# A change to a kernel

A Trainium2 kernel in Tile. Each change is traced through the code before it is run; then its result is given, and at the end why.

## The inputs

From the reference program:

~~~python
D_MODEL = 2048
BATCH = 1
SEQ = 512
DEPTH = 1
GDN_HEADS = 8
GDN_DK = 128
GDN_DV = 128
GDN_CONV = 4
GDN_CHUNK = 64
GDN_QK = GDN_HEADS * GDN_DK
GDN_V = GDN_HEADS * GDN_DV
GDN_CONV_CH = 2 * GDN_QK + GDN_V
SWA_HEADS = 16
SWA_KV_HEADS = 4
SWA_HEAD_DIM = 64
SWA_WINDOW = 128
SWA_BLOCK = 128
SWA_Q = SWA_HEADS * SWA_HEAD_DIM
SWA_KV = SWA_KV_HEADS * SWA_HEAD_DIM
REL_BUCKETS = 32
REL_MAX_DIST = 128
EPS = 1e-6
IN_SPLITS = (GDN_QK, GDN_QK, GDN_V, GDN_V, GDN_HEADS, GDN_HEADS,
             SWA_Q, SWA_KV, SWA_KV, SWA_Q, D_MODEL, D_MODEL)
IN_COLS = sum(IN_SPLITS)
kernel_name = "hybrid_gdn_swa_gated_merge_block"
_first_inputs = setup_inputs
_narrow_inputs = setup_inputs
~~~

The reference program's inputs, by name, type and shape:

~~~text
x: float32 [1, 512, 2048]
c: float32 [1, 2048]
w_ada: float32 [1, 2048, 6144]
b_ada: float32 [1, 6144]
norm_gain: float32 [1, 2048]
w_in: float32 [1, 2048, 10768]
conv_w: float32 [1, 4, 3072]
a_log: float32 [1, 8]
dt_bias: float32 [1, 8]
gdn_norm_gain: float32 [1, 128]
q_norm_gain: float32 [1, 64]
k_norm_gain: float32 [1, 64]
sinks: float32 [1, 16]
rel_bias: float32 [32, 16]
w_branch_gdn: float32 [1, 1024, 2048]
w_branch_swa: float32 [1, 1024, 2048]
w_out: float32 [1, 2048, 2048]
~~~

## The kernel

This version passes the check below. Parts that the changes do not touch are left out, as marked.

~~~python
from contextlib import ExitStack
import concourse.bass as bass
import concourse.tile as tile
from concourse import mybir
from concourse._compat import with_exitstack
F32 = mybir.dt.float32
F32R = mybir.dt.float32r
I32 = mybir.dt.int32
AF = mybir.ActivationFunctionType
ALU = mybir.AluOpType
AX = mybir.AxisListType
PSUM = bass.MemoryType.PSUM
DRAM = bass.MemoryType.DRAM
P = 128
T = 512
NT = T // P
D = 2048
KT = D // P
GH = 8
SH = 16
KVH = 4
HD = 64
EPS = 1e-6
QA, KA, VA, ZA, BA = 0, 1024, 2048, 3072, 4096
QB, KB, ZB, GLA, GLB = 4112, 5136, 5648, 6672, 8720
NEG = -1e30
NS4, NS2 = 22, 6
PXU = 6
NORM = {2: (0, 1), 3: (2, 3)}
LATE, EARLY, LAG = 44, 1, 2
WAIT, WAIT2, SOLVE = 3, 4, (1300.0, 1300.0)
POOL = ((0, 84),)
STAGES = ((0, 2), (2, 2), (4, 2), (6, 2), (8, 2), (10, 2), (12, 4))
ADA = ["VAVAVAVV", "AVAVAVVV", "AVAVAVAV"]
@with_exitstack
def tile_hybrid_block(
    ctx: ExitStack,
    tc: tile.TileContext,
    x, c, w_ada, b_ada, norm_gain, w_in, conv_w, a_log, dt_bias, gdn_norm_gain,
    q_norm_gain, k_norm_gain, sinks, rel_bias, w_branch_gdn, w_branch_swa, w_out,
    cst, out,
):
    nc = tc.nc
    V, S, G, TE, SY = nc.vector, nc.scalar, nc.gpsimd, nc.tensor, nc.sync
    x, out = x[0], out[0]
    w_ada, w_in, w_out = w_ada[0], w_in[0], w_out[0]
    w_bg, w_bs = w_branch_gdn[0], w_branch_swa[0]
    kp = ctx.enter_context(tc.tile_pool(name="kp", bufs=1))
    hp = ctx.enter_context(tc.tile_pool(name="hp", bufs=1))
    wp = ctx.enter_context(tc.tile_pool(name="wp", bufs=3))
    sp = ctx.enter_context(tc.tile_pool(name="sp", bufs=1))
    tp = ctx.enter_context(tc.tile_pool(name="tp", bufs=2))
    pa = ctx.enter_context(tc.tile_pool(name="pa", bufs=4, space=PSUM))
    pq = ctx.enter_context(tc.tile_pool(name="pq", bufs=4, space=PSUM))
    dp = ctx.enter_context(tc.tile_pool(name="dp", bufs=1, space=DRAM))
    ctx.enter_context(tc.manual_schedule())
    uid = [0]
    def nm(s):
        uid[0] += 1
        return f"{s}_{uid[0]}"
    def s4(name, dt=F32):
        return sp.tile([P, 1024], dt, tag="s4", name=nm(name), bufs=NS4)
    def s2(name, dt=F32):
        return sp.tile([P, 512], dt, tag="s2", name=nm(name), bufs=NS2)
    def hslot(q, w, name, dt=F32):
        return hp.tile([P, 4, 512], dt, tag=f"h{q}{('hi', 'lo')[w]}", name=nm(name))
    def small(name, n, bufs=2):
        return tp.tile([P, n], F32, tag=f"{name}", name=nm(name), bufs=bufs)
    def side(name):
        return pq.tile([P, 512], F32, tag="side", name=nm(name))
    def acc(name):
        return pa.tile([P, 512], F32, tag="acc", name=nm(name))
    def v3(t, a):
        return t.rearrange("p (a n) -> p a n", a=a)
    def flat(t):
        return t.rearrange("p a n -> p (a n)")
    def bc(t, n):
        return t.unsqueeze(len(t.shape)).broadcast_to([*t.shape, n])
    vecs = v3(s4("vecs")[:, 0:256], 2)
    V.memset(vecs, 0.0)
    cs = kp.tile([P, 640], F32, name="cs")
# ... lines 82 to 87 left out
    S.dma_start(cs[:, 128:640], cst[:, 128:640])
    ident = cs[:, 0:128]
    uincl = cs[:, 128:256]
    alow = cs[:, 256:384]
    ones = cs[:, 384:512]
    onehot = cs[0:32, 512:640]
    one = kp.tile([P, 1], F32, name="one")
    V.memset(one, 1.0)
    xt = [[None, None] for _ in range(NT)]
    for hf in range(2):
        for t in range(NT):
            if hf == 0:
                if t % 2 == 0:
                    x2 = v3(flat(hslot(2, t // 2, "x2")), 2)
                xx = x2[:, t % 2]
            else:
                xx = s4("x")
            SY.dma_start(xx, x[t * P:(t + 1) * P, hf * 1024:(hf + 1) * 1024])
            xt[t][hf] = xx
    xss = kp.tile([P, 2, NT], F32, name="xss")
    junk = s4("junk")
    def square(hf, t):
        S.activation(junk, xt[t][hf], AF.Square, accum_out=xss[:, hf, t:t + 1])
    for t in range(NT):
        square(0, t)
    rows = kp.tile([P, 32], F32, name="rows")
    relb = kp.tile([32, 16], F32, name="relb")
    gkrow = kp.tile([P, HD], F32, name="gkrow")
    krow = s2("krow")[:, 0:HD]
    wab = s4("wab")
    V.memset(wab[:, KT * 16:KT * 16 + 96], 0.0)
    def late_loads():
        SY.dma_start(rows[:, 0:8], a_log.broadcast_to([P, 8]))
        SY.dma_start(rows[:, 8:16], dt_bias.broadcast_to([P, 8]))
        SY.dma_start(rows[:, 16:32], sinks.broadcast_to([P, 16]))
        SY.dma_start(relb, rel_bias)
        SY.dma_start(gkrow, q_norm_gain.broadcast_to([P, HD]))
        SY.dma_start(krow, k_norm_gain.broadcast_to([P, HD]))
        SY.dma_start(v3(wab[:, 0:KT * 16], KT), w_in[:, BA:BA + 16].rearrange("(a p) n -> p a n", p=P))
    cols = kp.tile([P, 2, P], F32, name="cols")
    ps = side("ps_cols")
    for i in range(2):
        TE.transpose(ps[:, i * P:(i + 1) * P], vecs[:, i], ident)
    V.tensor_copy(flat(cols), ps[:, 0:256])
    gains = cols[:, 0, 16:32]
    cw = cols[:, 1]
    ghalf = kp.tile([P, 1], F32, name="ghalf")
    def sigmoid(o, xin, tmp):
        V.tensor_scalar(tmp, xin, -1.0, 87.0, op0=ALU.mult, op1=ALU.min)
        S.activation(tmp, tmp, AF.Exp)
        V.tensor_scalar(tmp, tmp, 1.0, None, op0=ALU.add)
        V.reciprocal(o, tmp)
    cc = kp.tile([P, 2, 16], F32, name="cc")
    sigmoid(cc[:, 0], cols[:, 0, 0:16], cc[:, 1])
    V.tensor_tensor(cc[:, 0], cc[:, 0], cols[:, 0, 0:16], op=ALU.mult)
    ccol = cc[:, 0]
    def rsqrt(o, xin, n, scale, eps):
        v = small("rs_v", n)
        t = small("rs_t", n)
        V.tensor_scalar(v, xin, float(scale), float(eps), op0=ALU.mult, op1=ALU.add)
        V.tensor_scalar(t.bitcast(I32), v.bitcast(I32), 1, None, op0=ALU.logical_shift_right)
        V.tensor_scalar(o.bitcast(I32), t.bitcast(I32), -1, 0x5F3759DF, op0=ALU.mult, op1=ALU.add)
        for _ in range(3):
            V.tensor_tensor(t, o, o, op=ALU.mult)
            V.scalar_tensor_tensor(t, t, -0.5, v, op0=ALU.mult, op1=ALU.mult)
            V.scalar_tensor_tensor(o, t, 1.5, o, op0=ALU.add, op1=ALU.mult)
    def split(hi, lo, src, E=V):
        S.copy(hi, src)
        E.tensor_tensor(lo, src, hi.bitcast(F32), op=ALU.subtract)
    def mm3(o, whi, wlo, mhi, mlo, start, stop):
        TE.matmul(o, lhsT=whi, rhs=mhi, start=start, stop=False)
        TE.matmul(o, lhsT=whi, rhs=mlo, start=False, stop=False)
        TE.matmul(o, lhsT=wlo, rhs=mhi, start=False, stop=stop)
    units, halves = [], []
    raws, casts = {}, {}
    lanes = []
    def unit(src, a):
        units.append((src, a))
        return len(units) - 1
    def half(u, view, mm, after=None):
        halves.append((u, view, mm, after))
    def before(s, f):
        u, view, mm, after = halves[s]
        def g(hi, lo):
            f()
            mm(hi, lo)
        halves[s] = (u, view, g, after)
    def by_rows(a, hf):
        return lambda raw: v3(raw, a)[:, hf * (a // 2):(hf + 1) * (a // 2)]
    def by_cols(a, hf):
        n = 512 // a
        return lambda raw: v3(raw, a)[:, :, hf * n:(hf + 1) * n]
    def w_dma(u):
        if u < len(units):
            src, a = units[u]
            raws[u] = wp.tile([P, 1024], F32, tag="wraw", name=nm("wraw"), bufs=3)
            SY.dma_start(v3(raws[u], a), src.rearrange("(a p) n -> p a n", p=P))
    def w_cast(s):
        if s < len(halves):
            u, view = halves[s][:2]
            hi = wp.tile([P, 512], F32R, tag="whi", name=nm("whi"), bufs=4)
            lo = wp.tile([P, 512], F32R, tag="wlo", name=nm("wlo"), bufs=4)
            src = view(raws[u])
            hi, lo = v3(hi, src.shape[1]), v3(lo, src.shape[1])
            split(hi, lo, src, G if any(a <= s < b for a, b in POOL) else V)
            casts[s] = (hi, lo)
    ndma = [0]
    def run(n):
        for _ in range(n):
            s = run.s
            run.s += 1
            while ndma[0] < len(units) and ndma[0] <= halves[min(s + 3, len(halves) - 1)][0] + 1:
                w_dma(ndma[0])
                ndma[0] += 1
            w_cast(s + 2)
            for l_ in list(lanes):
                if next(l_, l_) is l_:
                    lanes.remove(l_)
            u, hf, mm, after = halves[s]
            mm(*casts.pop(s))
            if after:
                after()
    run.s = 0
    cons, rel, hot = [], [], []
    def consumer():
        while True:
            while rel:
                rel.pop(0)()
            if hot:
                hot.pop(0)()
            if cons:
                cons.pop(0)()
            yield
    hhi, hlo = [None] * 4, [None] * 4
    AB = kp.tile([P, 2, KT], F32, name="AB")
    ada_v = w_ada.rearrange("(a p) (s n) -> p a s n", p=P, s=3)
    NP = 64
    wada = {}
    def ada_dma(p):
        if p >= NP:
            return
        j, u = divmod(p, 8)
        if p < 40 and u < 4:
            if u % 2 == 0:
                ada_dma.w2 = v3(flat(hslot(1 if j == 1 else 3, u // 2, "wada")), 2)
            w = ada_dma.w2[:, u % 2]
        else:
            w = s4("wada")
        w = w.rearrange("p (k s n) -> p k s n", k=2, s=2)
        for s_ in range(2):
            SY.dma_start(w[:, :, s_], ada_v[:, 2 * u:2 * u + 2, s_, 256 * j:256 * j + 256])
        wada[p] = w
    def ada_steps():
        for j in range(8):
            who = ADA[min(j, 2)]
            ps = side("ps_mod")
            acc_, px = {}, []
            def add(E, t, col):
                if E == "V":
                    if E in acc_:
                        V.scalar_tensor_tensor(acc_[E], t, col, acc_[E], op0=ALU.mult, op1=ALU.add)
                    else:
                        acc_[E] = v3(s2("accv"), 2)
                        V.tensor_scalar(acc_[E], t, col, None, op0=ALU.mult)
                else:
                    if E not in acc_:
                        acc_[E] = v3(s2("acca"), 2)
                        S.activation(acc_[E], t, AF.Copy, scale=col)
                    else:
                        S.activation(t, t, AF.Copy, scale=col)
                        G.tensor_tensor(acc_[E], acc_[E], t, op=ALU.add)
            for u in range(8):
                w = wada.pop(8 * j + u)
                for i in range(2):
                    add(who[u], w[:, i], ccol[:, 2 * u + i:2 * u + i + 1])
                if j == 0:
                    pass
                elif u > 3:
                    ada_dma(8 * j + u + 8)
                elif u % 2:
                    ada_dma(8 * j + u + 7)
                    ada_dma(8 * j + u + 8)
                if u == PXU:
                    for i in range(2):
                        k = 2 * j + i
                        px.append(side("ps_xT"))
                        hfk, kk = divmod(k * P, 1024)
                        for t in range(NT):
                            TE.transpose(px[i][:, t * P:(t + 1) * P], xt[t][hfk][:, kk:kk + P], ident)
                if j > 0 and u in NORM:
                    for t in NORM[u]:
                        normal(t, 256 * j, 256 * j + 256)
                yield
            sums = [acc_["A"], acc_["V"]] if j == 0 else [acc_["V"]]
            if j > 0:
                V.tensor_tensor(acc_["V"], acc_["V"], acc_["A"], op=ALU.add)
                for _ in range(LAG):
                    yield
            for n, a_ in enumerate(sums):
                for i in range(4):
                    col = 2 * i + n
                    TE.matmul(ps[:, col:col + 1], lhsT=flat(a_)[:, i * P:(i + 1) * P], rhs=one, start=True, stop=True)
            md = small("md", 4)
            V.tensor_reduce(md, ps[:, 0:8].rearrange("p (a n) -> p a n", n=2)[:, :, 0:len(sums)], axis=AX.X, op=ALU.add)
            ks = slice(2 * j, 2 * j + 2)
            V.tensor_tensor(AB[:, :, ks], v3(md, 2), cols[:, 0, 32:64].rearrange("p (w k) -> p w k", w=2)[:, :, ks],
                            op=ALU.add)
            V.scalar_tensor_tensor(AB[:, 1, ks], AB[:, 1, ks], 1.0, gains[:, ks], op0=ALU.add, op1=ALU.mult)
            q, r = divmod(2 * j, 4)
            if r == 0:
                hhi[q] = hslot(q, 0, "hhi", F32R)
                hlo[q] = hslot(q, 1, "hlo", F32R)
            for i in range(2):
                k = 2 * j + i
                a_, b_ = AB[:, 1, k:k + 1], AB[:, 0, k:k + 1]
                hf = s2("hf")
                S.activation(hhi[q][:, r + i], px[i], AF.Identity, scale=a_, bias=b_)
                V.tensor_scalar(hf, px[i], a_, b_, op0=ALU.mult, op1=ALU.add)
                V.tensor_tensor(hlo[q][:, r + i], hf, hhi[q][:, r + i].bitcast(F32), op=ALU.subtract)
            yield
    def th_tile():
        return tp.tile([P, T], F32, tag="th", name=nm("th"), bufs=2)
    def conv_steps(o, src, ct):
        st = {}
        def tap(s):
            wcol = (3 - s) * 24 + ct
            V.scalar_tensor_tensor(st["o"][:, s:], src[:, :T - s], cw[:, wcol:wcol + 1], st["o"][:, s:],
                                   op0=ALU.mult, op1=ALU.add)
        def a():
            st["o"] = o()
            S.activation(st["o"], src, AF.Copy, scale=cw[:, 3 * 24 + ct:3 * 24 + ct + 1])
            tap(1)
            tap(2)
        def b():
            tap(3)
            th = th_tile()
            S.activation(th, st["o"], AF.Tanh, scale=0.5)
            V.scalar_tensor_tensor(st["o"], th, 1.0, st["o"], op0=ALU.add, op1=ALU.mult)
        return [a, b]
    def silu2(o, src):
        th = th_tile()
        S.activation(th, src, AF.Tanh, scale=0.5)
        V.scalar_tensor_tensor(o, th, 1.0, src, op0=ALU.add, op1=ALU.mult)
    zd = dp.tile([4, P, 1024], F32, name="zd")
    oad = dp.tile([8, P, 1024], F32, name="oad")
    tgd = dp.tile([16, P, 1024], F32, name="tgd")
    class Group:
        def __init__(self, g):
            self.g = g
            self.kq, self.vT, self.zs = [None] * 4, [None] * 2, [None] * 2
            order = (KA, QA, ZA, VA)
            self.kinds = (0, 1, 3, 2)
            self.cols = [o + 512 * g + 256 * i for o in order for i in range(2)]
        def dst(self, kind, h):
            if kind == 2:
                if self.vT[h // 2] is None:
                    self.vT[h // 2] = v3(s4("vT"), 2)
                return self.vT[h // 2][:, h % 2]
            if self.kq[h] is None:
                self.kq[h] = v3(s4("kq"), 2)
            return self.kq[h][:, kind]
        def use(self, ci, m, src):
            h, kind = 2 * (ci % 2) + m, self.kinds[ci // 2]
            queue = hot if self.g else cons
            if kind == 3:
                def z():
                    if h % 2 == 0:
                        self.zs[h // 2] = v3(s4("zs"), 2)
                    silu2(self.zs[h // 2][:, h % 2], src)
                def put():
                    SY.dma_start(zd[2 * self.g + h // 2], flat(self.zs[h // 2]))
                queue.extend([z, put] if h % 2 else [z])
            else:
                queue.extend(conv_steps(lambda: self.dst(kind, h), src, self.cols[ci] // P + m))
    def plan_T(w, col, consume, nk=4, tiles=None):
        st = {}
        tiles = tiles or h_tile
        def mm(kq, hf):
            def f(hi, lo):
                if not st:
                    st["ac"] = [acc("acc") for _ in range(2)]
                for m in range(2):
                    ms = slice(m * P, (m + 1) * P)
                    for i in range(2):
                        k = kq * 4 + hf * 2 + i
                        mm3(st["ac"][m], hi[:, i, ms], lo[:, i, ms], *tiles(k), k == 0, k == 4 * nk - 1)
            return f
        def after():
            for m in range(2):
                consume(m, st["ac"][m])
        for kq in range(nk):
            u = unit(w[kq * 512:(kq + 1) * 512, col:col + 256], 4)
            for hf in range(2):
                half(u, by_rows(4, hf), mm(kq, hf), after if kq == nk - 1 and hf == 1 else None)
    def plan_tok(w, col, tile_of, consume, last=False):
        st = {}
        def mm(k):
            def f(hi, lo):
                if not st:
                    while hot:
                        hot.pop(0)()
                    st["ac"] = [acc("acct") for _ in range(NT)]
                st[k] = hi[:, 0], lo[:, 0]
                if last and k == KT - 2:
                    return
                for t in range(NT):
                    tsl = slice(t * P, (t + 1) * P)
                    for k_ in (k - 1, k) if last and k == KT - 1 else (k,):
                        wh, wl = st[k_]
                        sh, sl = (z[:, tsl] for z in tile_of(k_))
                        TE.matmul(st["ac"][t], lhsT=sh, rhs=wh, start=(k_ == 0), stop=False)
                        TE.matmul(st["ac"][t], lhsT=sh, rhs=wl, start=False, stop=False)
                        TE.matmul(st["ac"][t], lhsT=sl, rhs=wh, start=False, stop=(k_ == KT - 1))
                    if k == KT - 1:
                        consume(t, st["ac"][t])
            return f
# ... lines 404 to 407 left out
    def h_tile(k):
        q, r = divmod(k, 4)
        return hhi[q][:, r], hlo[q][:, r]
    g0, g1 = Group(0), Group(1)
    part = {}
    def plan_start():
        last = len(STAGES) - 1
        for si, (k0, nk) in enumerate(STAGES):
            for cp in range(0, 8, 2):
                st = {}
                def mm(ci, ks, st=st, k0=k0, nk=nk):
                    def f(hi, lo):
                        if ci not in st:
                            st[ci] = [acc("acc0") for _ in range(2)]
                        for m in range(2):
                            ms = slice(m * P, (m + 1) * P)
                            for i, k in enumerate(ks):
                                mh_, _ = h_tile(k)
                                TE.matmul(st[ci][m], lhsT=hi[:, i, ms], rhs=mh_, start=(k == k0), stop=False)
                                TE.matmul(st[ci][m], lhsT=lo[:, i, ms], rhs=mh_, start=False, stop=False)
                        for m in range(2):
                            ms = slice(m * P, (m + 1) * P)
                            for i, k in enumerate(ks):
                                _, ml_ = h_tile(k)
                                TE.matmul(st[ci][m], lhsT=hi[:, i, ms], rhs=ml_, start=False,
                                          stop=(k == k0 + nk - 1))
                    return f
                def after(ci, si=si, st=st):
                    def f():
                        def step():
                            if si == 0:
                                part[ci] = v3(s4("part"), 2)
                            for m in range(2):
                                if si == 0:
                                    S.copy(part[ci][:, m], st[ci][m])
                                else:
                                    V.tensor_tensor(part[ci][:, m], st[ci][m], part[ci][:, m], op=ALU.add)
                                if si == last:
                                    g0.use(ci, m, part[ci][:, m])
                        rel.append(step)
                    return f
                ks = slice(k0 * P, (k0 + nk) * P)
                if nk == 2:
                    u = unit(w_in[ks, g0.cols[cp]:g0.cols[cp] + 512], 2)
                    for i in range(2):
                        half(u, by_cols(2, i), mm(cp + i, (k0, k0 + 1)), after(cp + i))
                else:
                    us = [unit(w_in[ks, g0.cols[cp + i]:g0.cols[cp + i] + 256], 4) for i in range(2)]
                    for hf in range(2):
                        for i in range(2):
                            half(us[i], by_rows(4, hf), mm(cp + i, (k0 + 2 * hf, k0 + 2 * hf + 1)),
                                 after(cp + i) if hf else None)
    gv = kp.tile([P, 10, 32], F32, name="gv")
    beta, hbeta, gg, eG, ekd, egl = (gv[:, i] for i in range(6))
    t0, t1, t2, t3 = (gv[:, 6 + i] for i in range(4))
    alr = kp.tile([P, P], F32R, name="alr")
    def hc(t):
        return t.rearrange("p (h c) -> p h c", h=GH)
    def gdn_gates():
        nw = KT * 32
        wabr = s4("wabr", F32R)
        S.copy(wabr[:, nw:nw + 96], wab[:, KT * 16:KT * 16 + 96])
        wab3, wabr3 = v3(wab[:, 0:KT * 16], KT), v3(wabr[:, 0:nw], KT)
        S.copy(wabr3[:, :, 0:16], wab3)
        V.tensor_tensor(wabr3[:, :, 16:32], wab3, wabr3[:, :, 0:16].bitcast(F32), op=ALU.subtract)
        S.copy(alr, alow)
        S.activation(rows[:, 0:8], rows[:, 0:8], AF.Exp)
        yield
        psab = side("ps_ab")
        for k in range(KT):
            q, r = divmod(k, 4)
            ws = wabr[:, 32 * k:32 * k + P]
            TE.matmul(psab, lhsT=ws, rhs=hhi[q][:, r], start=(k == 0), stop=False)
# ... lines 481 to 489 left out
        ab = kp.tile([P, NT, 16], F32, name="ab")
# ... lines 491 to 500 left out
        S.activation(t2, t2, AF.Exp, scale=-1.0)
        V.tensor_scalar(t1, t1, 1.0, None, op0=ALU.add)
        V.reciprocal(beta, t1)
        V.tensor_scalar(hbeta, beta, 0.5, None, op0=ALU.mult)
        V.tensor_scalar(t1, t0, 0.0, None, op0=ALU.max)
        V.tensor_scalar(t3, t2, 2.0, None, op0=ALU.add)
        V.reciprocal(t3, t3)
        V.tensor_tensor(t2, t2, t3, op=ALU.mult)
        V.tensor_tensor(t3, t2, t2, op=ALU.mult)
# ... lines 510 to 514 left out
        V.tensor_tensor(t0, t0, t2, op=ALU.mult)
        V.tensor_tensor(t0, t0, t1, op=ALU.add)
# ... lines 517 to 529 left out
    def gdn_group(gr):
        g, kq, vT = gr.g, gr.kq, gr.vT
        hs = slice(16 * g, 16 * g + 16)
        def gs(t):
            return t[:, hs]
        def g3(t):
            return t.rearrange("p (h c) -> p h c", h=4)
        def decay(c_):
            ugt = s4("ug", F32R)
            ug = ugt.rearrange("p (w h n) -> p w h n", w=2, h=4)
            for w, t in ((0, t1), (1, t0)):
                G.tensor_tensor(ug[:, w], uincl.unsqueeze(1).broadcast_to([P, 4, P]),
                                bc(g3(gs(t))[:, :, c_], P), op=ALU.mult)
            return ugt
        def decay2(ugt):
            psd = side("ps_dec")
            for w in range(2):
                TE.matmul(psd, lhsT=alr, rhs=ugt[:, w * 512:(w + 1) * 512], start=(w == 0), stop=(w == 1))
            dec = s2("dec")
            S.activation(dec, psd, AF.Exp)
            d3 = v3(dec, 4)
            G.affine_select(d3, d3, pattern=[[0, 4], [1, P]], compare_op=ALU.is_ge, fill=0.0,
                            base=0, channel_multiplier=-1)
            return d3
        dec, ugs = {}, {}
        ss = small("ss", 32)
        junkp = tp.tile([P, P], F32, tag="junkp", name=nm("junkp"), bufs=1)
# ... lines 557 to 571 left out
        rr = tp.tile([P, 6, 16], F32, tag="rr", name=nm("rr"), bufs=2)
# ... lines 573 to 575 left out
        V.tensor_tensor(bk, gs(beta), rk, op=ALU.mult)
        V.scalar_tensor_tensor(nbe, bk, -1.0, gs(eG), op0=ALU.mult, op1=ALU.mult)
        V.tensor_tensor(kd, gs(ekd), rk, op=ALU.mult)
# ... lines 579 to 581 left out
        for c_ in range(NT + 1):
# ... lines 583 to 608 left out
        scr = dp.tile([2, 64, 1024], F32, name=nm("scr"))
# ... lines 610 to 621 left out
        for _ in range(WAIT):
            yield
        cost = 0.0
        for j in range(31):
            n, m = 31 - j, j + 1
            tmp = tp.tile([P, 256], F32, tag="slv", name=nm("slv"), bufs=1)
# ... lines 628 to 636 left out
        XN = s4("XN")
# ... lines 638 to 641 left out
        ZM = v3(s4("ZM"), 16)
# ... lines 643 to 645 left out
        for _ in range(WAIT2):
# ... lines 647 to 694 left out
        for c_ in range(NT):
# ... lines 696 to 718 left out
        for c_ in range(NT):
            cs_ = slice(c_ * P, (c_ + 1) * P)
            vn = v3(s2("vn"), 4)
            if c_ > 0:
                pk = side("ps_ks")
                R = v3(s2("R"), 4)
# ... lines 725 to 773 left out
        V.tensor_tensor(os_, os_, rq, op=ALU.mult)
        V.tensor_tensor(os_, os_, rq, op=ALU.mult)
        f = small("of", 16)
        rsqrt(f, os_, 16, 1.0 / P, EPS)
        V.tensor_tensor(f, f, rq, op=ALU.mult)
# ... lines 779 to 792 left out
    vecd = dp.tile([16, P, 384], F32, name="vecd")
    def swa_bias():
        vec = s4("vec")[0:16, 0:384]
        G.memset(vec, NEG)
        psv = side("ps_vec")
        TE.matmul(psv[0:16, 0:P], lhsT=relb, rhs=onehot, start=True, stop=True)
        S.copy(vec[:, 128:256], psv[0:16, 0:P])
        G.dma_start(vecd, vec.unsqueeze(1).broadcast_to([16, P, 384]))
        yield
    qtok = {}
    kvt = []
    sq = kp.tile([P, 20, NT], F32, name="sq")
    rs_ = kp.tile([P, 20, NT], F32, name="rs_")
# ... lines 806 to 809 left out
            def step():
                if ch == 2 and t % 2 == 0:
                    kvt.append(v3(s4("kvt"), 2))
                if ch < 2 and t % 2 == 0:
                    qtok[ch, t // 2] = v3(s4("qtok"), 2)
                S.copy((qtok[ch, t // 2] if ch < 2 else kvt[t // 2])[:, t % 2], a)
            def step2():
                a = (qtok[ch, t // 2] if ch < 2 else kvt[t // 2])[:, t % 2]
                j2 = th_tile()
                S.activation(j2[:, 0:n * HD], a[:, 0:n * HD], AF.Square)
                V.tensor_reduce(sq[:, ch * 8:ch * 8 + n, t], j2[:, 0:n * HD].rearrange("p (h d) -> p h d", d=HD),
                                axis=AX.X, op=ALU.add)
# ... lines 822 to 827 left out
        def turn_keys(kT_):
            for h in range(4):
                pt = side("ps_kT")
                for t in range(NT):
                    TE.transpose(pt[:, t * P:(t + 1) * P],
                                 kd_[t // 2][:, t % 2, h].rearrange("p w d -> p (w d)").bitcast(F32), ident)
                if h % 2 == 0:
                    kT_.append(v3(s4("kT", F32R), 2))
                S.copy(kT_[h // 2][:, h % 2], pt)
                if h % 2 == 1:
                    yield
        def k3(t):
            return kvt[t // 2][:, t % 2, 0:256].rearrange("p (h d) -> p h d", d=HD)
# ... lines 841 to 856 left out
    class Attn:
        def __init__(self, g):
            self.g = g
        def norm(self):
            g = self.g
            rsqrt(flat(rs_[:, 4 * g:4 * g + 4]), flat(sq[:, 4 * g:4 * g + 4]), 16, 1.0 / HD, EPS)
            self.qhl = [s4("qhl", F32R).rearrange("p (t h w d) -> p t h w d", t=2, h=4, w=2) for _ in range(2)]
        def prep(self, ts):
            g = self.g
            for t in ts:
                q3 = qtok[g // 2, t // 2][:, t % 2, (g % 2) * 256:(g % 2 + 1) * 256]
                q3 = q3.rearrange("p (h d) -> p h d", d=HD)
                V.tensor_tensor(q3, q3, bc(rs_[:, 4 * g:4 * g + 4, t], HD), op=ALU.mult)
                qv = self.qhl[t // 2][:, t % 2]
                S.copy(qv[:, :, 0], q3)
                V.tensor_tensor(qv[:, :, 1], q3, qv[:, :, 0].bitcast(F32), op=ALU.subtract)
        def load(self):
            self.bias = v3(s4("bias"), 4)
            SY.dma_start(self.bias, bass.AP(vecd.tensor, vecd.offset + (4 * self.g) * P * 384 + 127,
                                            [[383, P], [P * 384, 4], [1, 256]]))
        def turn_q(self, i):
            if i == 0:
                self.qT = []
            self.qT.append(v3(s4("qT", F32R), 2))
            for h in (2 * i, 2 * i + 1):
                pt = side("ps_qT")
                for t in range(NT):
                    TE.transpose(pt[:, t * P:(t + 1) * P],
                                 self.qhl[t // 2][:, t % 2, h].rearrange("p w d -> p (w d)").bitcast(F32), ident)
                S.copy(self.qT[i][:, h % 2], pt)
        def logits(self, n):
# ... lines 888 to 897 left out
            mx = tp.tile([P, 5, 4], F32, tag="mx", name=nm("mx"), bufs=4)
# ... lines 899 to 907 left out
        def soft(self, n, pe, mx):
            n0 = 128 if n == 0 else 0
            for h in range(4):
                S.activation(pe[:, h, n0:], pe[:, h, n0:], AF.Exp, bias=mx[:, 2, h:h + 1],
                             accum_out=mx[:, 3, h:h + 1])
            S.activation(mx[:, 4], mx[:, 4], AF.Exp)
        def turn(self, n, pe):
            pT = {}
            for kb in range(1 if n == 0 else 0, 2):
                pt = side("ps_pT")
                for h in range(4):
                    TE.transpose(pt[:, h * P:(h + 1) * P], pe[:, h, kb * P:(kb + 1) * P], ident)
                pT[kb] = s2("pT")
                if kb:
                    S.copy(pT[kb], pt)
                else:
                    V.tensor_copy(pT[kb], pt)
            return pT
# ... lines 926 to 941 left out
        def finish(self):
            ob = obT[self.g]
            for i in range(2):
                pt = side("ps_obT")
                for n in range(NT):
                    TE.transpose(pt[:, n * P:(n + 1) * P], self.osb[:, n, i * P:(i + 1) * P], ident)
                V.tensor_tensor(ob[:, i], pt, ob[:, i], op=ALU.mult)
        def store(self):
            SY.dma_start(oad[4 + self.g], flat(obT[self.g]))
    def swa_attend():
# ... lines 952 to 961 left out
        NI = 16
# ... lines 963 to 988 left out
    def plan_z(g):
        zsb = []
        def consume(m, a):
            def step():
                if m == 0:
                    zsb.append(v3(s4("zsb"), 2))
                silu2(zsb[0][:, m], a)
                if m == 1:
                    obT.append(zsb[0])
            hot.append(step)
        plan_T(w_in, ZB + 256 * g, consume)
    def plan_gl(ph, m2):
        st = {}
        def consume(m, a):
            def step():
                if m == 0:
                    st["t"] = v3(s4("tg"), 2)
                S.activation(st["t"][:, m], a, AF.Tanh, scale=0.5)
            def put():
                SY.dma_start(tgd[ph * 8 + m2], flat(st["t"]))
            hot.extend([step, put] if m else [step])
        plan_T(w_in, (GLB if ph else GLA) + 256 * m2, consume)
    opair = {}
    def load_branches():
        for i in range(8):
            o_ = s4("oT")
            SY.dma_start(o_, oad[i])
            yield
            yield
            h_, l_ = s4("oh", F32R), s4("ol", F32R)
            for hf in range(2):
                hs = slice(hf * 512, (hf + 1) * 512)
                split(h_[:, hs], l_[:, hs], o_[:, hs])
                yield
            opair[i] = (v3(h_, 2), v3(l_, 2))
# ... lines 1024 to 1026 left out
        def tiles(ph):
            def f(k):
                h_, l_ = opair[4 * ph + k // 2]
                return h_[:, k % 2], l_[:, k % 2]
            return f
        def load():
            both = v3(flat(hslot(3, m2 % 2, "tg")), 2) if m2 < 6 else None
            for ph in range(2):
                t = both[:, ph] if m2 < 6 else s4("tg")
                tg[ph] = v3(t, 2)
                G.dma_start(t, tgd[ph * 8 + m2])
        def consume(ph):
            def f(m, a):
                ac[ph, m] = a
                def step():
                    V.scalar_tensor_tensor(tg[ph][:, m], tg[ph][:, m], 1.0, a, op0=ALU.add, op1=ALU.mult)
                def merge():
                    V.tensor_tensor(tg[0][:, m], tg[0][:, m], tg[1][:, m], op=ALU.add)
                    q, r = divmod(2 * m2 + m, 4)
                    if r == 0:
                        mh[q] = hslot(q, 0, "mh", F32R)
                        ml[q] = hslot(q, 1, "ml", F32R)
                    split(mh[q][:, r], ml[q][:, r], tg[0][:, m])
                hot.extend([step, merge] if ph else [step])
            return f
        first = len(halves)
# ... lines 1053 to 1062 left out
            def load(ku):
                us[ku] = v3(s4("wgate"), 2)
                SY.dma_start(us[ku], w_ada[ku * 256:(ku + 1) * 256, 2 * D + ch * 512:2 * D + (ch + 1) * 512]
                             .rearrange("(a p) n -> p a n", p=P))
# ... lines 1067 to 1089 left out
    def m_tile(k):
        return mh[k // 4][:, k % 4], ml[k // 4][:, k % 4]
    def plan_out(ch):
        csl = slice(ch * 512, (ch + 1) * 512)
        xo = []
        def load():
            for i in range(2):
                xo.append(v3(s4("xo"), 2))
                SY.dma_start(xo[i], x[i * 256:(i + 1) * 256, csl].rearrange("(t p) n -> p t n", p=P))
        def fin(t, a):
            y = s4("y")[:, 0:512]
            def step():
                V.tensor_tensor(y, a, gates[ch], op=ALU.mult)
            def step2():
                E = G if ch == 3 and t < 2 else V
                E.tensor_tensor(y, y, xo[t // 2][:, t % 2], op=ALU.add)
                SY.dma_start(out[t * P:(t + 1) * P, csl], y)
            if ch == 3:
                step()
                step2()
            else:
                rel.append(step)
                cons.append(step2)
        first = len(halves)
        plan_tok(w_out, ch * 512, m_tile, fin, last=(ch == 3))
        before(first, load)
    plan_start()
    n_start = len(halves)
    for ci, col in enumerate(g1.cols):
        plan_T(w_in, col, lambda m, a, ci=ci: g1.use(ci, m, a))
    n_g1 = len(halves)
    for m2 in range(8):
        plan_gl(0, m2)
    n_gla = len(halves)
    for ch in (2, 0, 1):
        plan_swa(ch)
    n_swa = len(halves)
    for g in range(4):
        plan_z(g)
    for m2 in range(8):
        plan_gl(1, m2)
    n_glb = len(halves)
    for m2 in range(8):
        plan_y(m2)
    n_y = len(halves)
    for ch in range(4):
        plan_out(ch)
    for p in range(16):
        if p in (8, 11, 14):
            w_dma(ndma[0])
            ndma[0] += 1
        ada_dma(p)
    for t in range(NT):
        square(1, t)
    xs = small("xs", NT)
    xr = kp.tile([P, NT], F32, name="xr")
    ada = ada_steps()
    def normal(t, a, b):
        xx = xt[t][a // 1024][:, a % 1024:(b - 1) % 1024 + 1]
        S.activation(xx, xx, AF.Copy, scale=xr[:, t:t + 1])
    next(ada)
    V.tensor_tensor(xs, xss[:, 0], xss[:, 1], op=ALU.add)
    rsqrt(xr, xs, NT, 1.0 / D, EPS)
    next(ada)
    for t in range(NT):
        normal(t, 0, 256)
    V.tensor_scalar(ghalf, cols[:, 0, 80:81], 0.5, None, op0=ALU.mult)
    for _ in range(5):
        next(ada)
    next(ada)
    w_cast(0)
    w_cast(1)
    next(ada)
    lanes.append(consumer())
    def start_lane():
        need, t = [], 0
        for k0, nk in STAGES:
            need += [t] if nk == 2 else [t, t + 2]
            t += 4 * nk
        N = 9 + LAG
        done, t0 = N, run.s
        while done < 8 * N:
            t = run.s - t0 + 1
            want = max(N + (N * j) * (t / max(need[j] - EARLY, 1) if t < need[j] - EARLY else 1) for j in range(1, 8))
            while done < min(8 * N, want - 1e-6):
                next(ada)
                done += 1
            yield
    lanes.append(start_lane())
    run(LATE)
    late_loads()
    run(n_start - LATE)
    V.scalar_tensor_tensor(gkrow, gkrow, HD ** -0.5, krow, op0=ALU.mult, op1=ALU.mult)
    def gdn_all():
        yield from gdn_gates()
        while cons:
            yield
        yield from gdn_group(g0)
        while run.s < n_g1 + 5:
            yield
        yield from gdn_group(g1)
        yield from swa_bias()
        while run.s < n_swa + 2 or cons:
            yield
        yield from swa_attend()
        yield from load_branches()
    def keys_lane():
        while run.s < n_gla + 18 or cons:
            yield
        yield from swa_keys()
    def gate_lane():
        while run.s < n_glb + 2:
            yield
        yield from gate_all()
# ... lines 1204 to 1214 left out
_INS = ["x", "c", "w_ada", "b_ada", "norm_gain", "w_in", "conv_w", "a_log", "dt_bias", "gdn_norm_gain",
# ... lines 1216 to 1233 left out
def kernel(**inputs):
# ... lines 1235 to 1239 left out
    for name in _INS:
        a = np.ascontiguousarray(inputs[name])
        arrays[f"in_{name}_dram"] = a
        args.append(nc.dram_tensor(f"in_{name}_dram", a.shape, mybir.dt.from_np(a.dtype), kind="ExternalInput").ap())
    cst = _constants()
    arrays["in_cst_dram"] = cst
    args.append(nc.dram_tensor("in_cst_dram", cst.shape, F32, kind="ExternalInput").ap())
    args.append(nc.dram_tensor("out_0_dram", (1, T, D), F32, kind="ExternalOutput").ap())
# ... lines 1248 to 1252 left out
~~~

## The check

Each version is built for the chip and then run in the instruction-level simulator with its race detector on. The run must end, and the outputs must be finite and agree with the reference within bounds. A version can fail by a data race, a semaphore race, a deadlock, NaN or inf, wrong values, a read of memory that it has not written, or a refusal by the build. The simulator fills memory that was never written with NaN and refuses most reads of bytes that still belong to an earlier tile. Tile gives a tile its slot at its first write; tiles of one tag take their slots in the order in which the code first writes them, while other ready work may be reordered; a deadlock over slots is found when the kernel is built.

## Change 1, to the kernel above

~~~diff
--- before.py
+++ after.py
@@ -25,13 +25,10 @@
 QB, KB, ZB, GLA, GLB = 4112, 5136, 5648, 6672, 8720
 NEG = -1e30
 NS4, NS2 = 22, 6
-PXU = 6
-NORM = {2: (0, 1), 3: (2, 3)}
-LATE, EARLY, LAG = 44, 1, 2
+LATE = 44
 WAIT, WAIT2, SOLVE = 3, 4, (1300.0, 1300.0)
-POOL = ((0, 84),)
-STAGES = ((0, 2), (2, 2), (4, 2), (6, 2), (8, 2), (10, 2), (12, 4))
-ADA = ["VAVAVAVV", "AVAVAVVV", "AVAVAVAV"]
+STAGES = ((0, 2), (2, 2), (4, 4), (8, 4), (12, 4))
+PEROWS = (16, 8, 8, 4, 4)
 @with_exitstack
 def tile_hybrid_block(
     ctx: ExitStack,
@@ -141,6 +138,9 @@
     sigmoid(cc[:, 0], cols[:, 0, 0:16], cc[:, 1])
     V.tensor_tensor(cc[:, 0], cc[:, 0], cols[:, 0, 0:16], op=ALU.mult)
     ccol = cc[:, 0]
+    cpad = v3(s2("cpad"), 16)
+    V.memset(cpad, 0.0)
+    V.tensor_copy(cpad[:, :, 0], ccol)
     def rsqrt(o, xin, n, scale, eps):
         v = small("rs_v", n)
         t = small("rs_t", n)
@@ -151,9 +151,9 @@
             V.tensor_tensor(t, o, o, op=ALU.mult)
             V.scalar_tensor_tensor(t, t, -0.5, v, op0=ALU.mult, op1=ALU.mult)
             V.scalar_tensor_tensor(o, t, 1.5, o, op0=ALU.add, op1=ALU.mult)
-    def split(hi, lo, src, E=V):
+    def split(hi, lo, src):
         S.copy(hi, src)
-        E.tensor_tensor(lo, src, hi.bitcast(F32), op=ALU.subtract)
+        V.tensor_tensor(lo, src, hi.bitcast(F32), op=ALU.subtract)
     def mm3(o, whi, wlo, mhi, mlo, start, stop):
         TE.matmul(o, lhsT=whi, rhs=mhi, start=start, stop=False)
         TE.matmul(o, lhsT=whi, rhs=mlo, start=False, stop=False)
@@ -189,7 +189,7 @@
             lo = wp.tile([P, 512], F32R, tag="wlo", name=nm("wlo"), bufs=4)
             src = view(raws[u])
             hi, lo = v3(hi, src.shape[1]), v3(lo, src.shape[1])
-            split(hi, lo, src, G if any(a <= s < b for a, b in POOL) else V)
+            split(hi, lo, src)
             casts[s] = (hi, lo)
     ndma = [0]
     def run(n):
@@ -221,90 +221,113 @@
     hhi, hlo = [None] * 4, [None] * 4
     AB = kp.tile([P, 2, KT], F32, name="AB")
     ada_v = w_ada.rearrange("(a p) (s n) -> p a s n", p=P, s=3)
-    NP = 64
+    homes = {}
+    pieces = []
+    for g_, (k0_, nk_) in enumerate(STAGES):
+        per = 4 // nk_
+        pieces += [(g_, r_, per) for r_ in range(0, KT, per)]
+    HOMES = ["3", "3", "3", "3", "1", "1", "1", "1"] + ["s"] * 4 + ["3"] * 4
+    HOMES += ["1"] * 4 + ["s"] * 4 + ["2"] * 4 + ["3"] * 4
+    HOMES += ["s"] * 4 + ["3"] * 4 + ["s"] * 4 + ["3"] * 4
+    HOMES += ["s"] * 4 + ["3"] * 4 + ["s"] * 4 + ["3"] * 4
     wada = {}
-    def ada_dma(p):
-        if p >= NP:
-            return
-        j, u = divmod(p, 8)
-        if p < 40 and u < 4:
-            if u % 2 == 0:
-                ada_dma.w2 = v3(flat(hslot(1 if j == 1 else 3, u // 2, "wada")), 2)
-            w = ada_dma.w2[:, u % 2]
+    nada = [0]
+    def ada_dma(n=1):
+        for _ in range(n):
+            p = nada[0]
+            if p >= len(pieces):
+                return
+            nada[0] += 1
+            g, r, per = pieces[p]
+            if HOMES[p] == "s":
+                w = s4("wada")
+            else:
+                if p % 2 == 0:
+                    ada_dma.w2 = v3(flat(hslot(int(HOMES[p]), p // 2 % 2, "wada")), 2)
+                w = ada_dma.w2[:, p % 2]
+            k0, nk = STAGES[g]
+            c0, n_ = k0 * P, nk * P
+            if per == 1:
+                SY.dma_start(v3(w, 2), ada_v[:, r, 0:2, c0:c0 + n_])
+            else:
+                w4 = w.rearrange("p (k s n) -> p k s n", k=per, s=2)
+                for s_ in range(2):
+                    SY.dma_start(w4[:, :, s_], ada_v[:, r:r + per, s_, c0:c0 + n_])
+            for i in range(per):
+                wada[g, r + i] = w[:, i * (1024 // per):(i + 1) * (1024 // per)]
+    xnT = {}
+    def turn_x(k, E):
+        if k % 2 == 0:
+            xnT[k // 2] = v3(s4("xnT"), 2)
+        pt = side("ps_xT")
+        hfk, kk = divmod(k * P, 1024)
+        for t in range(NT):
+            TE.transpose(pt[:, t * P:(t + 1) * P], xt[t][hfk][:, kk:kk + P], ident)
+        if E is S:
+            S.copy(xnT[k // 2][:, k % 2], pt)
         else:
-            w = s4("wada")
-        w = w.rearrange("p (k s n) -> p k s n", k=2, s=2)
-        for s_ in range(2):
-            SY.dma_start(w[:, :, s_], ada_v[:, 2 * u:2 * u + 2, s_, 256 * j:256 * j + 256])
-        wada[p] = w
-    def ada_steps():
-        for j in range(8):
-            who = ADA[min(j, 2)]
-            ps = side("ps_mod")
-            acc_, px = {}, []
-            def add(E, t, col):
-                if E == "V":
-                    if E in acc_:
-                        V.scalar_tensor_tensor(acc_[E], t, col, acc_[E], op0=ALU.mult, op1=ALU.add)
-                    else:
-                        acc_[E] = v3(s2("accv"), 2)
-                        V.tensor_scalar(acc_[E], t, col, None, op0=ALU.mult)
+            V.tensor_copy(xnT[k // 2][:, k % 2], pt)
+    def ada_group(g, ahead):
+        k0, nk = STAGES[g]
+        nb = nk // 2
+        first = [p_[0] for p_ in pieces].index(g)
+        rows_ = [side("ps_row") for _ in range(nb)]
+        npe = PEROWS[g]
+        av = None
+        for q4 in range(4):
+            for half_ in range(2):
+                rs = range(4 * q4 + 2 * half_, 4 * q4 + 2 * half_ + 2)
+                if 4 * q4 < npe:
+                    if half_ == 1:
+                        for b_ in range(nb):
+                            for r in range(4 * q4, 4 * q4 + 4):
+                                j = r % 4
+                                TE.matmul(rows_[b_][32 * j:32 * j + 32], lhsT=cpad[:, r],
+                                          rhs=wada[g, r][:, b_ * 512:b_ * 512 + 512],
+                                          start=(q4 == 0), stop=(4 * q4 + 4 == npe))
+                        for r in range(4 * q4, 4 * q4 + 4):
+                            del wada[g, r]
                 else:
-                    if E not in acc_:
-                        acc_[E] = v3(s2("acca"), 2)
-                        S.activation(acc_[E], t, AF.Copy, scale=col)
-                    else:
-                        S.activation(t, t, AF.Copy, scale=col)
-                        G.tensor_tensor(acc_[E], acc_[E], t, op=ALU.add)
-            for u in range(8):
-                w = wada.pop(8 * j + u)
-                for i in range(2):
-                    add(who[u], w[:, i], ccol[:, 2 * u + i:2 * u + i + 1])
-                if j == 0:
-                    pass
-                elif u > 3:
-                    ada_dma(8 * j + u + 8)
-                elif u % 2:
-                    ada_dma(8 * j + u + 7)
-                    ada_dma(8 * j + u + 8)
-                if u == PXU:
-                    for i in range(2):
-                        k = 2 * j + i
-                        px.append(side("ps_xT"))
-                        hfk, kk = divmod(k * P, 1024)
-                        for t in range(NT):
-                            TE.transpose(px[i][:, t * P:(t + 1) * P], xt[t][hfk][:, kk:kk + P], ident)
-                if j > 0 and u in NORM:
-                    for t in NORM[u]:
-                        normal(t, 256 * j, 256 * j + 256)
-                yield
-            sums = [acc_["A"], acc_["V"]] if j == 0 else [acc_["V"]]
-            if j > 0:
-                V.tensor_tensor(acc_["V"], acc_["V"], acc_["A"], op=ALU.add)
-                for _ in range(LAG):
-                    yield
-            for n, a_ in enumerate(sums):
-                for i in range(4):
-                    col = 2 * i + n
-                    TE.matmul(ps[:, col:col + 1], lhsT=flat(a_)[:, i * P:(i + 1) * P], rhs=one, start=True, stop=True)
-            md = small("md", 4)
-            V.tensor_reduce(md, ps[:, 0:8].rearrange("p (a n) -> p a n", n=2)[:, :, 0:len(sums)], axis=AX.X, op=ALU.add)
-            ks = slice(2 * j, 2 * j + 2)
-            V.tensor_tensor(AB[:, :, ks], v3(md, 2), cols[:, 0, 32:64].rearrange("p (w k) -> p w k", w=2)[:, :, ks],
-                            op=ALU.add)
-            V.scalar_tensor_tensor(AB[:, 1, ks], AB[:, 1, ks], 1.0, gains[:, ks], op0=ALU.add, op1=ALU.mult)
-            q, r = divmod(2 * j, 4)
-            if r == 0:
-                hhi[q] = hslot(q, 0, "hhi", F32R)
-                hlo[q] = hslot(q, 1, "hlo", F32R)
-            for i in range(2):
-                k = 2 * j + i
-                a_, b_ = AB[:, 1, k:k + 1], AB[:, 0, k:k + 1]
-                hf = s2("hf")
-                S.activation(hhi[q][:, r + i], px[i], AF.Identity, scale=a_, bias=b_)
-                V.tensor_scalar(hf, px[i], a_, b_, op0=ALU.mult, op1=ALU.add)
-                V.tensor_tensor(hlo[q][:, r + i], hf, hhi[q][:, r + i].bitcast(F32), op=ALU.subtract)
-            yield
+                    for r in rs:
+                        w = wada.pop((g, r))
+                        col = ccol[:, r:r + 1]
+                        if av is None:
+                            av = s4("accv")[:, 0:512 * nb]
+                            V.tensor_scalar(av, w, col, None, op0=ALU.mult)
+                        else:
+                            V.scalar_tensor_tensor(av, w, col, av, op0=ALU.mult, op1=ALU.add)
+                used = first + (8 * q4 + 4 * half_ + 4) // (8 // nk)
+                ada_dma(used + ahead - nada[0])
+                yield
+        sums = s4("asum")[:, 0:512 * nb] if av is None else av
+        for b_ in range(nb):
+            bs = slice(b_ * 512, b_ * 512 + 512)
+            if av is None:
+                S.copy(sums[:, bs], rows_[b_])
+            else:
+                V.tensor_tensor(sums[:, bs], rows_[b_], av[:, bs], op=ALU.add)
+        yield
+        ps = side("ps_mod")
+        for i in range(2 * nk):
+            TE.matmul(ps[:, i:i + 1], lhsT=sums[:, i * P:(i + 1) * P], rhs=one, start=True, stop=True)
+        ks = slice(k0, k0 + nk)
+        V.tensor_tensor(AB[:, :, ks], v3(ps[:, 0:2 * nk], 2),
+                        cols[:, 0, 32:64].rearrange("p (w k) -> p w k", w=2)[:, :, ks], op=ALU.add)
+        V.scalar_tensor_tensor(AB[:, 1, ks], AB[:, 1, ks], 1.0, gains[:, ks], op0=ALU.add, op1=ALU.mult)
+        q, r0 = divmod(k0, 4)
+        if r0 == 0:
+            hhi[q] = hslot(q, 0, "hhi", F32R)
+            hlo[q] = hslot(q, 1, "hlo", F32R)
+        for i in range(nk):
+            k, r = k0 + i, r0 + i
+            a_, b_ = AB[:, 1, k:k + 1], AB[:, 0, k:k + 1]
+            src = xnT[k // 2][:, k % 2]
+            hf = s2("hf")
+            S.activation(hhi[q][:, r], src, AF.Identity, scale=a_, bias=b_)
+            S.activation(hf, src, AF.Identity, scale=a_, bias=b_)
+            V.tensor_tensor(hlo[q][:, r], hf, hhi[q][:, r].bitcast(F32), op=ALU.subtract)
+            if i % 2:
+                yield
     def th_tile():
         return tp.tile([P, T], F32, tag="th", name=nm("th"), bufs=2)
     def conv_steps(o, src, ct):
@@ -452,10 +475,10 @@
                     for i in range(2):
                         half(u, by_cols(2, i), mm(cp + i, (k0, k0 + 1)), after(cp + i))
                 else:
-                    us = [unit(w_in[ks, g0.cols[cp + i]:g0.cols[cp + i] + 256], 4) for i in range(2)]
-                    for hf in range(2):
-                        for i in range(2):
-                            half(us[i], by_rows(4, hf), mm(cp + i, (k0 + 2 * hf, k0 + 2 * hf + 1)),
+                    for i in range(2):
+                        u = unit(w_in[ks, g0.cols[cp + i]:g0.cols[cp + i] + 256], 4)
+                        for hf in range(2):
+                            half(u, by_rows(4, hf), mm(cp + i, (k0 + 2 * hf, k0 + 2 * hf + 1)),
                                  after(cp + i) if hf else None)
     gv = kp.tile([P, 10, 32], F32, name="gv")
     beta, hbeta, gg, eG, ekd, egl = (gv[:, i] for i in range(6))
@@ -1134,47 +1157,51 @@
     n_y = len(halves)
     for ch in range(4):
         plan_out(ch)
-    for p in range(16):
-        if p in (8, 11, 14):
-            w_dma(ndma[0])
-            ndma[0] += 1
-        ada_dma(p)
+    ada_dma(6)
+    w_dma(0)
+    ada_dma(2)
+    w_dma(1)
+    ndma[0] = 2
+    ada_dma(4)
     for t in range(NT):
         square(1, t)
     xs = small("xs", NT)
     xr = kp.tile([P, NT], F32, name="xr")
-    ada = ada_steps()
-    def normal(t, a, b):
-        xx = xt[t][a // 1024][:, a % 1024:(b - 1) % 1024 + 1]
-        S.activation(xx, xx, AF.Copy, scale=xr[:, t:t + 1])
-    next(ada)
     V.tensor_tensor(xs, xss[:, 0], xss[:, 1], op=ALU.add)
     rsqrt(xr, xs, NT, 1.0 / D, EPS)
+    for hf in range(2):
+        for t in range(NT):
+            V.tensor_scalar(xt[t][hf], xt[t][hf], xr[:, t:t + 1], None, op0=ALU.mult)
+    V.tensor_scalar(ghalf, cols[:, 0, 80:81], 0.5, None, op0=ALU.mult)
+    ada = ada_group(0, -8)
+    for _ in range(4):
+        next(ada)
+    for k in range(4):
+        turn_x(k, (S, V)[k % 2])
     next(ada)
-    for t in range(NT):
-        normal(t, 0, 256)
-    V.tensor_scalar(ghalf, cols[:, 0, 80:81], 0.5, None, op0=ALU.mult)
-    for _ in range(5):
-        next(ada)
     next(ada)
+    for k in range(4, 8):
+        turn_x(k, (S, V)[k % 2])
     w_cast(0)
     w_cast(1)
-    next(ada)
+    for _ in range(4):
+        next(ada)
     lanes.append(consumer())
     def start_lane():
-        need, t = [], 0
-        for k0, nk in STAGES:
-            need += [t] if nk == 2 else [t, t + 2]
-            t += 4 * nk
-        N = 9 + LAG
-        done, t0 = N, run.s
-        while done < 8 * N:
-            t = run.s - t0 + 1
-            want = max(N + (N * j) * (t / max(need[j] - EARLY, 1) if t < need[j] - EARLY else 1) for j in range(1, 8))
-            while done < min(8 * N, want - 1e-6):
-                next(ada)
-                done += 1
-            yield
+        s = 0
+        for g in range(1, len(STAGES)):
+            n = 4 * STAGES[g - 1][1]
+            steps = ada_group(g, 8)
+            total = 9 + STAGES[g][1] // 2
+            done = 0
+            for i in range(n):
+                want = total if i == n - 1 else total * (i + 1) // n
+                while done < want:
+                    next(steps)
+                    done += 1
+                if g == 1:
+                    turn_x(8 + i, S)
+                yield
     lanes.append(start_lane())
     run(LATE)
     late_loads()
~~~

### Trace

1. The diff in order.
   - Constants: `STAGES` becomes (0,2),(2,2),(4,4),(8,4),(12,4). `PEROWS` is new. `POOL`, `ADA`, `NORM` and others go, with `NS4` still 22.
   - `cpad`: an `s2` tile viewed [128,16,32], zeroed, with column 0 holding `ccol`.
   - `split`: always on VectorE.
   - `ada_dma`: 64 pieces placed by `HOMES` in `h1`, `h2`, `h3` or tag `s4`.
   - `turn_x`: transposes into a `side` bank, then copies to `xnT`, eight new `s4` tiles.
   - `ada_group`: row sums by PE into `ps_row`, the rest on VectorE into `accv` (`s4`), then `ps_mod`, `AB`, `hhi`, `hlo`.
   - `plan_start`: four-row stages ordered unit by unit.
   - Driver: 12 pieces up front, x scaled once, a new `start_lane`.

2. Indices of the pieces. `per` is 2,2,1,1,1, so the pieces number 8+8+16+16+16 = 64. `HOMES` has 16+16+16+16 = 64 entries. For `per` 2, `w` is (k,s,n) = 2x2x256 and `wada[g, r+i]` is 512 wide. For `per` 1 it is 2x512 wide. `first` is 0, 8, 16, 32, 48. The shapes close.

3. Do the four matmuls per `q4` clear one another? They write `rows_[b_][32*j:32*j+32]`, j = 0..3, and `start=(q4 == 0)` occurs once per quadrant. The Trainium skill's PSUM page gives the cleared region as the bank times the quadrants written, so the groups are independent. Start partitions 0, 32, 64, 96 are legal. Columns 1..31 of `cpad` are zero, so every partition is written and the `one` matmul sums four partial rows. `stop` falls at q4 = 3, 1, 1, 0, 0. This closes.

4. `ps_mod` layout. `sums` is s0 then s1, each nk*128 wide, so columns 0..nk-1 are shift and nk..2nk-1 scale, which `v3(ps[:, 0:2 * nk], 2)` matches. Each matmul starts and stops alone in its column, and only bits are cleared, so the data stays. This closes.

5. Does any `h` piece wait for its own consumer? Group 1 issues 12..16, then 17, 18, 19. `h3` was drained in group 0, and so was `h1`. Group 2 issues 24..27 into `h2`, whose `x2` data was last read by `turn_x` k < 8. Pieces 28,29 follow the reads of 12,13; 36,37 follow the pops of 28,29 in step 7. In group 4, 60,61 follow 52,53. `hhi[3]` follows 60..63. All close.

6. Step counts. Group 0 gets 4+1+1+4 = 10 `next` calls, and the group has 8+1+1 yields, so `hhi[0]` rows 0,1 are written before `run`. Groups with nk = 4 have 11, equal to `total`. This closes.

7. Does tag `s4` fit in 22 slots through stage 0? Live after group 0: four `x` tiles (`turn_x` k = 8..15 reads all four), `wab` (memset early, read in `gdn_gates` after the start run), pieces 8..11, and `xnT` pairs 1, 2, 3. That is 4+1+4+3 = 12; `vecs`, `junk`, `asum` and pair 0 are finished.

8. By hand, using `want = total * (i + 1) // n` with total 10, n 8: 1, 2, 3, 5, 6, 7, 8, 10. The consumer lane runs first and makes `part[s-1]`.
   - s=0: step 1, pair 4: 13.
   - s=1: part 0 gives 14; step 2 frees pieces 8,9: 12.
   - s=2: part 1, then pair 5: 14.
   - s=3: part 2 gives 15; step 4 frees 10,11, giving 13; step 5 adds `accv` and piece 20 (used 13, plus 8 is 21): 15.
   - s=4: part 3, piece 21, pair 6: 18.
   - s=5: part 4, piece 22: 20.
   - s=6: part 5 gives 21; step 8 issues piece 23: 22. Then `turn_x(14, S)` opens pair 7: 23.

9. Check of that sum at s=6: x 4, `wab` 1, `xnT` pairs 1..6 6, parts 0..5 6, pieces 20..23 4, `accv` 1, total 22. Pair 7 finds no slot. At s=7 part 6 would ask for another before any release.

10. Could a release come from work already queued? The copy `S.copy(xnT[k // 2][:, k % 2], pt)` waits on ScalarE, whose queue is strict FIFO.
    - `accv` is released by the `ps_mod` matmuls of step 10, after the VectorE add of step 9. At s=7, `w_cast(9)` comes earlier: its `S.copy(hi, src)` is behind the stuck copy, and its VectorE subtract waits for that `hi`. The add of step 9 stands behind that subtract.
    - The `x` tiles need the transposes of k = 15, which PE meets after the `ps_mod` matmuls, which need that add.
    - Pair 1 is released by the ScalarE activations of step 10, behind the stuck copy.
    - Pieces 20..23 are read in group 2; the parts are read in stage 1; `wab` is read after the start. All of these are later.
    In program order the cycle is closed: ScalarE waits for a slot, VectorE for ScalarE, PE for VectorE.

11. Would reordering open it? If `w_cast(9)` and steps 9 and 10 moved ahead of the pair 7 copy, `accv` would free one slot and pair 1 another. The kernel enters `tc.manual_schedule()`, which points to the written order; how far the builder departs from it is not printed.

12. Does the replaced code show the same excess? Its peak holds x 4, `wab` 1, parts 8 and pieces 8 (j=4, u=4: 36..39 and 40..44 less the popped one), 21 in all, with `px` left in PSUM. It stays within 22; the eight `xnT` tiles are the new load.

13. Other places, briefly. Tag `s2` holds `cpad`, `krow` and rotating `hf`, within 6. Tag `side` holds at most two `ps_row` banks plus rotating ones, within 4. `xr` is written before the VectorE scaling of x, and every x read follows it. The left-out bodies (`gate_all`, `plan_y`, others) are not judged.

14. Weighing. Arithmetic, regions and first writes close. The `s4` demand of 23 at s=6 and 24 at s=7 against `NS4` = 22 is met first, and its releases stand behind the waiting copy. The forecast is a slot deadlock found at the build, with reordering as the only way out.

Verdict before the run: it deadlocks (chance of passing: 14 in 100).

### Result

The version deadlocked.

~~~text
DeadlockException: Deadlock detected!
Tile xnT_104_523 (needed by I-529, InstTensorCopy from kernel.py::267) is waiting for a slot of tag 's4' of pool 'sp' (bufs=22); all of that tag's slots are held by accv_79_422, part_102_516, part_63_350, part_69_382, part_78_414, part_86_451, part_95_485, wab_10_116, wada_103_521, wada_80_425, wada_87_456, wada_96_490, x_4_98, x_5_100, x_6_102, x_7_104, xnT_30_230, xnT_33_247, xnT_36_260, xnT_56_323, xnT_71_387, xnT_88_458.
Tile wraw_126_615 (needed by I-616, InstDMACopy from kernel.py::184) is waiting for a slot of tag 'wraw' of pool 'wp' (bufs=3); all of that tag's slots are held by wraw_108_544, wraw_75_408, wraw_92_479.
If the tiles on a line above must be live at the same time, raise bufs= for their tag or give some of them another tag.
  line 1275, in kernel: with tile.TileContext(nc) as tc:
~~~

## Trying a fix

Steps 8 to 10 found it: the message's 22 holders are step 9's list, with `xnT_104_523` as pair 7. The `x` tiles must go before the parts accumulate, so `start_lane` has to turn two columns of x per call, over four calls.

~~~diff
--- before.py
+++ after.py
@@ -1200,6 +1200,7 @@
                     next(steps)
                     done += 1
-                if g == 1:
-                    turn_x(8 + i, S)
+                if g == 1 and i < 4:
+                    for k in (8 + 2 * i, 9 + 2 * i):
+                        turn_x(k, S)
                 yield
     lanes.append(start_lane())
~~~

Pair 7 is now the 17th `s4` tile, at s=3, and the four `x` tiles then leave 13. Later peaks are 20, at s=7 and at s=12, when pieces 32..35 are loaded; groups 3 and 4 stay below that. Two transposes per call rotate through `side` beside one `ps_row`, so its four banks suffice. The risk is a fault in values, or in a left-out body, that the deadlock hid. Chance of passing: 82 in 100.

The patched version passed the check.

The run confirms that turning x earlier ends the slot deadlock; its counts were not printed, and the patched version was not run on a chip. The patch cures the fault. It gives up spreading the turns over eight calls. "`start_lane` has to turn two columns" is too strong: fewer `s4` pieces would also lower the count. "at s=12, when pieces 32..35 are loaded": 32 and 33 are issued at s=11.

## Why change 1 failed

The rule comes from the message and the code: when all `NS4` slots of tag `s4` are held, the first write of the next tile waits for a release, and it deadlocks when every such release itself waits, through data, a slot or an engine's order, on that write. Before the change the transposed x stayed in PSUM as `px` until `hhi` and `hlo` were made from it, so no `xnT` copy lived in this tag beside the `x` tiles.

On a chip. The build stops while the instructions are being ordered, so no program exists and nothing reaches a chip.

The trace in hindsight. The forecast was right, and steps 8 to 10 decided it: their count and the blocked releases hold. Step 11 was left open, because how far the builder reorders is not printed; the result settles that no reordering opened the cycle. Step 13 did not judge the left-out bodies; the patched version passed, so the check found no second fault there. Step 13 is too wide in saying that every x read follows the scaling: `square` reads x before it, as it must, and the reads by `turn_x` follow it. The trace did not foresee the `wraw` line, though step 10 has the stuck casts that likely cause it.

To carry over. When a change adds long-lived tiles to a shared tag, count the tag's live tiles at each loop trip. Where the count passes `bufs`, check that some release can happen without the write that waits for the slot, neither through data nor through an engine's order.
